# A change to a kernel

A Trainium2 kernel in raw Bass. Each change is traced through the code before it is run; then its result is given, and at the end why.

## The inputs

From the reference program:

~~~python
D_MODEL = 1024
BATCH = 1
SEQ = 512
DEPTH = 2
N_MIXERS = 2
N_CONV = (DEPTH + 1) // 2
N_ATTN = DEPTH // 2
CONV_WIDTH = 31
N_HEADS = 16
HEAD_DIM = D_MODEL // N_HEADS
BLOCK_Q = 128
PEER_HEADS = 8
PEER_DQ = 256
PEER_DQH = PEER_DQ // 2
N_KEYS = 128
N_EXPERTS = N_KEYS * N_KEYS
PEER_TOPK = 16
PEER_CHUNK = 128
ADA_CHUNKS = 6
EPS = 1e-6
kernel_name = 'hybrid_conv_stickbreak_peer_adaln'
_drawn_inputs = setup_inputs
def setup_inputs(seed: int = 0) -> dict:
    key = jax.random.key(seed)
    ks = jax.random.split(key, 24)
    D = D_MODEL
    n = jax.random.normal
    f = jnp.float32
    inv = D ** -0.5
    return {
        'x': n(ks[0], (BATCH, SEQ, D), f),
        'c': n(ks[1], (BATCH, D), f),
        'ada_w': n(ks[2], (DEPTH, D, ADA_CHUNKS * D), f) * (0.5 * inv),
        'ada_b': n(ks[3], (DEPTH, ADA_CHUNKS * D), f) * 0.01,
        'norm_mix_g': 1.0 + 0.02 * n(ks[4], (DEPTH, D), f),
        'norm_ffn_g': 1.0 + 0.02 * n(ks[5], (DEPTH, D), f),
        'cv_w_in': n(ks[6], (N_CONV, D, 2 * D), f) * inv,
        'cv_b_in': n(ks[7], (N_CONV, 2 * D), f) * 0.01,
        'cv_w_dw': n(ks[8], (N_CONV, CONV_WIDTH, D), f) * CONV_WIDTH ** -0.5,
        'cv_b_dw': n(ks[9], (N_CONV, D), f) * 0.01,
        'cv_ln_g': 1.0 + 0.02 * n(ks[10], (N_CONV, D), f),
        'cv_ln_b': n(ks[11], (N_CONV, D), f) * 0.01,
        'cv_w_out': n(ks[12], (N_CONV, D, D), f) * inv,
        'cv_b_out': n(ks[13], (N_CONV, D), f) * 0.01,
        'sb_w_qkv': n(ks[14], (N_ATTN, D, 3 * N_HEADS * HEAD_DIM), f) * inv,
        'sb_w_o': n(ks[15], (N_ATTN, N_HEADS * HEAD_DIM, D), f) * (N_HEADS * HEAD_DIM) ** -0.5,
        'pk_w_q': n(ks[16], (DEPTH, D, PEER_HEADS * PEER_DQ), f) * inv,
        'pk_keys': n(ks[17], (DEPTH, PEER_HEADS, 2, N_KEYS, PEER_DQH), f) * PEER_DQH ** -0.5,
        'pk_u': n(ks[18], (DEPTH, N_EXPERTS, D), f) * inv,
        'pk_v': n(ks[19], (DEPTH, N_EXPERTS, D), f),
        'final_g': 1.0 + 0.02 * n(ks[20], (D,), f),
    }
def setup_inputs(seed=0):
    import zlib
    import numpy as np
    out = dict(_drawn_inputs(seed))
    spreads = {}
    factors = {'norm_mix_g': 2.736,
     'cv_b_in': 4.221,
     'cv_b_dw': 3.205,
     'cv_ln_g': 2.922,
     'cv_ln_b': 4.126,
     'cv_b_out': 3.014,
     'final_g': 2.939}
    for name, (base, spread) in spreads.items():
        noise = np.random.default_rng([zlib.crc32(name.encode()), seed]).standard_normal(out[name].shape)
        drawn = base * np.exp(spread * noise) if base else spread * noise
        out[name] = __import__('jax').numpy.asarray(drawn.astype(out[name].dtype))
    for name, factor in factors.items():
        out[name] = (out[name] * factor).astype(out[name].dtype)
    return out
~~~

## The kernel

This version passes the check below. Parts that the changes do not touch are left out, as marked.

~~~python
from contextlib import ExitStack, contextmanager
import concourse.bass as bass
from concourse import mybir
F32 = mybir.dt.float32
I32 = mybir.dt.int32
U32 = mybir.dt.uint32
U16 = mybir.dt.uint16
BF16 = mybir.dt.bfloat16
ALU = mybir.AluOpType
ACT = mybir.ActivationFunctionType
AX = mybir.AxisListType
P = 128
D = 1024
SEQ = 512
DEPTH = 2
KB = D // P
TILES = SEQ // P
HALF = 2 * P
WIDTH = 31
HEADS = 16
HD = D // HEADS
PAIRS = HEADS // 2
PH = 8
NK = 128
TOPK = 16
PICKS = PH * TOPK
# ... lines 27 to 31 left out
NC = 256
CHUNK = KB * NC
UR = 8
VR = 4
BATCH = 8
BATCHES = PICKS // BATCH
ROUNDS = 2
ROUND = NK // ROUNDS
GROUP = 8
GROUPS = HALF // GROUP
SPARE = 2
QUAD = 4
PER_BATCH = NK // (2 * BATCHES)
# ... lines 45 to 52 left out
STRIP = 32
STRIPS = P // STRIP
# ... lines 55 to 60 left out
CHAIN = ([("glu", 0, h, i) for h in range(2) for i in range(8)] +
# ... lines 62 to 75 left out
OF_ADA = {_a: _n for _n, _a in enumerate(ADA)}
SH1, SC1, G1, SH2, SC2, G2 = range(0, ADA_CHUNKS, D // NC)
class Steps:
    def __init__(self, engine, sem, met):
        self.engine, self.sem, self.met, self.count, self.static = engine, sem, met, 0, 0
    def apart(self):
        self.engine.sem_inc(self.met, 1)
    def __call__(self, instruction):
        instruction.then_inc(self.sem, 1)
        self.count = self.count + 1
        self.static += 1
        self.engine.wait_ge(self.sem, self.count)
    def behind(self, instruction):
        instruction.then_inc(self.sem, 1)
        self.engine.wait_ge(self.sem, self.count)
        self.count = self.count + 1
        self.static += 1
    def free(self, instruction):
        instruction.then_inc(self.sem, 1)
        self.count = self.count + 1
        self.static += 1
# ... lines 97 to 106 stand in the diff
assert GROUP * ROUND <= 512 and BATCHES % 2 == 0 and SPARE * QUAD == GROUP and QUAD * ROUND == HALF
def build(nc, a, out):
    with ExitStack() as ctx:
        def sb(name, shape, dt=F32):
            return ctx.enter_context(nc.sbuf_tensor(name, shape, dt))
        def ps(name):
            return ctx.enter_context(nc.psum_tensor(name, [P, 512], F32))
        def sem(name):
            return ctx.enter_context(nc.semaphore(name))
        x = sb("x", [P, TILES, D])
        mod_rows = sb("mod_rows", [P, 3 * D])
        g1_row = mod_rows[:, 0:D]
        g2_row = sb("g2_row", [P, D])
        u_rows = sb("u_rows", [P, UR, D])
        v_rows = sb("v_rows", [P, VR, D])
        weights = sb("weights", [P, 2, CHUNK])
        h_rows = sb("h_rows", [P, 2, D])
        h_t = sb("h_t", [P, KB, HALF])
        scratch = sb("scratch", [P, 3 * D])
        region = sb("region", [P, (SPARE + ROUND) * HALF])
# ... lines 127 to 132 left out
        ident = sb("ident", [P, P])
# ... lines 134 to 142 left out
        iota_keys = sb("iota_keys", [P, NK])
# ... lines 144 to 158 left out
        gate_max = sb("gate_max", [P, 2, 2, PH])
        gate_sum = sb("gate_sum", [P, 2, 2, PH])
        gate_inv = sb("gate_inv", [P, 2, 2, PH])
        xn = scratch[:, 0:D]
        qs = scratch[:, D:2 * D].rearrange("p (s n) -> p s n", s=2)
        y_tmps = scratch[:, 2 * D:3 * D].rearrange("p (c n) -> p c n", c=2)
        y_tmp = scratch[:, 2 * D + 512:3 * D]
        hot2 = scratch[:, 0:2 * GROUP * NK].rearrange("p (s t n) -> p s t n", s=2, t=GROUP)
        hot1 = scratch[:, 2 * GROUP * NK:2 * GROUP * (NK + ROUND)].rearrange("p (s t n) -> p s t n", s=2, t=GROUP)
# ... lines 168 to 173 stand in the diff
               [u_rows[:, i:i + 2, :].rearrange("p r n -> p (r n)") for i in range(0, UR, 2)] + ada_slots)
        sub_keys = u_rows[:, 0:2, :].rearrange("p r n -> p (r n)")
        scores = [u_rows[:, 2:6, :].rearrange("p r n -> p (r n)").rearrange("p (t n) -> p t n", t=2),
                  v_rows[:, 0:4, :].rearrange("p r n -> p (r n)").rearrange("p (t n) -> p t n", t=2)]
        h_w = u_rows[:, 6:8, :].rearrange("p r n -> p (r n)").rearrange("p (k t) -> p k t", k=KB)
        columns_of = [h_t, h_w]
        keys_t = region[:, 0:4096].rearrange("p (k t) -> p k t", k=KB)
        values = region[:, 4096:8192].rearrange("p (t n) -> p t n", t=TILES)
        q_t = region[:, 8192:10240].rearrange("p (k t) -> p k t", k=KB)
        room = [[region[:, 10240 + i * 2048:10240 + (i + 1) * 2048] for i in range(3)],
                [r.rearrange("p r n -> p (r n)") for r in (u_rows[:, 2:4, :], v_rows[:, 0:2, :], u_rows[:, 4:6, :])]]
        beta_of, stay_of = ([r[i].rearrange("p (e t n) -> p e t n", e=2, t=2) for r in room] for i in (0, 2))
        a_t_of = [r[1].rearrange("p (e j q) -> p e j q", e=2, q=HALF) for r in room]
        PAST = WIDTH - 1
        LONG = PAST + SEQ
        u_t = region[:, 0:KB * LONG].rearrange("p (k t) -> p k t", k=KB)
        c_ts = [region[:, 4336 + i * 2048:6384 + i * 2048].rearrange("p (k t) -> p k t", k=KB) for i in range(2)]
        ln_rstd = region[:, 8432:8688]
        b_out_row = region[0:1, 8704:9728]
        c_sq = region[:, 12800:14848].rearrange("p (k t) -> p k t", k=KB)
        final_row = region[:, 0:1024]
        rank_room = [region[:, 10240:12288], u_rows[:, 2:4, :].rearrange("p r n -> p (r n)")]
        chosen_of = [r[:, 1024:1536].bitcast(BF16).rearrange("p (k n) -> p k n", k=TOPK) for r in rank_room]
        gates_0 = region[:, SPARE * HALF:].rearrange("p (i t) -> p i t", t=HALF)
        gates_1 = region[:, 0:ROUND * HALF].rearrange("p (q i r) -> p q i r", i=ROUND, r=QUAD)
        out_e = [ps(f"out_e{i}") for i in range(4)]
        acc = [ps("acc0"), ps("acc1")]
        mid = [ps("mid0"), ps("mid1")]
        turned = [acc[0], acc[1], mid[1]]
        UNITS = 2 * HEADS
        AFTER = FIRST
        PROJECTED = ((0, 1), (2,), (3, 4), (5,), (6, 7), (8,), (), ())
        def keys_seen(tt):
# ... lines 207 to 212 stand in the diff
            return cols[:, at:at + size] if i is None else cols[:, i + at:i + at + n]
        cols_in, b_out_in, final_in, keys_in = map(sem, ("cols_in", "b_out_in", "final_in", "keys_in"))
        x_in = [sem(f"x_in{h}") for h in range(2)]
        consts_ready = sem("consts_ready")
        weights_in = [sem(f"weights_in{i}") for i in range(2)]
        bias_in = sem("bias_in")
        now_in = [sem(f"now_in{i}") for i in range(NOW)]
        now_used = sem("now_used")
        ada_in = [sem(f"ada_in{i}") for i in range(2)]
        late_in = [sem(f"late_in{i}") for i in range(2)]
        late_used = sem("late_used")
        spare_in = [sem(f"spare_in{i}") for i in range(SPARES)]
        acc_full, acc_free, ada_used = sem("acc_full"), sem("acc_free"), sem("ada_used")
        c_silu_ready, c_pad_ready, strips_ready, ada_full, ada_ready, cols_full, rows_full, mod_ready, rows_ready, back_full = map(
            sem, ("c_silu_ready", "c_pad_ready", "strips_ready", "ada_full", "ada_ready", "cols_full", "rows_full", "mod_ready",
                  "rows_ready", "back_full"))
        root_ready, rstd_ready, xn_ready, xn_t_full, h_t_ready, h_rows_ready = map(
            sem, ("root_ready", "rstd_ready", "xn_ready", "xn_t_full", "h_t_ready", "h_rows_ready"))
        conv_ready, mean_full, centred, squared, var_full, dev_ready, normed, silu_ready = map(
            sem, ("conv_ready", "mean_full", "centred", "squared", "var_full", "dev_ready", "normed", "silu_ready"))
        scores_full, scores_ready = map(sem, ("scores_full", "scores_ready"))
# ... lines 234 to 239 stand in the diff
        u_in = [sem(f"u_in{i}") for i in range(UR)]
        v_in = [sem(f"v_in{i}") for i in range(VR)]
        u_used, v_used = sem("u_used"), sem("v_used")
        dots_ready, gelu_ready, acts_ready, x_dense, x_gather = map(
            sem, ("dots_ready", "gelu_ready", "acts_ready", "x_dense", "x_gather"))
        utab_in = [sem(f"utab_in{i}") for i in range(2)]
        vtab_in = [sem(f"vtab_in{i}") for i in range(2)]
        picks_t_full, picks_t_ready, hots_ready, hots_marked, hots_weighed, gates_full, gates_ready = map(
            sem, ("picks_t_full", "picks_t_ready", "hots_ready", "hots_marked", "hots_weighed", "gates_full", "gates_ready"))
        e_dots_full, e_gelu_ready, e_act_ready, vtab_used = map(
            sem, ("e_dots_full", "e_gelu_ready", "e_act_ready", "vtab_used"))
        act_steps, dve_steps, pool_steps = sem("act_steps"), sem("dve_steps"), sem("pool_steps")
        pool_waits_met, dve_waits_met = sem("pool_waits_met"), sem("dve_waits_met")
        last_root_ready, out_ready, stored = sem("last_root_ready"), sem("out_ready"), sem("stored")
        LAST = (2, 3, 0, 1)
        CREDIT = 2
        U_CREDIT, V_CREDIT = BATCH, BATCH
        def full(stage, l, h, i):
            return NUMBER[stage, l, h, i] + 1
        def free(stage, l, h, i):
            return CREDIT + NUMBER[stage, l, h, i] + 1
        def half_no(l, h):
            return 2 * l + h
        def norm_no(l, h, which, tt):
            return ((l * 2 + which) * 2 + (1 - h if l and not which else h)) * 2 + tt
        def normed_rows(h, which, tt):
            return h_rows[:, tt, :] if which and h else xn
        N_NORMS = 4 * 2 * DEPTH
# ... lines 268 to 273 stand in the diff
        def _(sp):
            sp.dma_start(cols[:, :], a["cols"]).then_inc(cols_in, 16)
            src = {("ada", 0): a["ada0"], ("ada", 1): a["ada1"], ("glu", 0): a["w_in"], ("out", 0): a["w_out"],
                   ("pk", 0): a["pk0"], ("qkv", 1): a["w_qkv"], ("out", 1): a["w_o"], ("pk", 1): a["pk1"]}
            def load(n):
                stage, l, h, i = CHAIN[n]
                if (stage, l, h) == ("qkv", 1, 1) and i in AHEAD:
                    sp.wait_ge(vtab_used, l * NK - 1 + n % 2)
                elif n >= 2:
# ... lines 283 to 285 left out
                sp.dma_start(weights[:, n % 2, :], src[stage, l][i, :, :]).then_inc(weights_in[n % 2], 16)
            def load_ada(l, i):
                n = OF_ADA[l, i]
                sp.wait_ge(*((ada_used, n - 1) if n >= 2 else (now_used, NOW)))
                sp.dma_start(ada_slots[n % 2], src["ada", l][i, :, :]).then_inc(ada_in[n % 2], 16)
# ... lines 291 to 297 left out
            def tables(l):
# ... lines 299 to 301 left out
                def v_in_(i, s):
                    sp.dma_start(weights[:, s, D:2 * D], a["pk_v"][bass.ds((i + l * NK) * NK, NK), :]).then_inc(vtab_in[s], 16)
# ... lines 304 to 332 left out
            for n in range(len(CHAIN)):
# ... lines 334 to 336 left out
                at = CHAIN[n]
# ... lines 338 to 345 left out
                if at[:3] == ("pk", 0, 1) and at[3] < SPARES:
                    sp.dma_start(spare_slots[at[3]], a["ada1"][ADA_CHUNKS - LATE - SPARES + at[3], :, :]).then_inc(spare_in[at[3]], 16)
# ... lines 348 to 354 left out
            sp.wait_ge(e_act_ready, DEPTH * NK)
# ... lines 356 to 361 left out
        def _(pool):
            steps = Steps(pool, pool_steps, pool_waits_met)
            steps(nc.gpsimd.memset(ident[:, :], 0.0))
            steps(nc.gpsimd.affine_select(out=ident[:, :], in_=ident[:, :], compare_op=ALU.not_equal, fill=1.0,
                                          base=0, pattern=[[-1, P]], channel_multiplier=1))
            steps(nc.gpsimd.memset(keep_past[:, :], 1.0))
            steps(nc.gpsimd.affine_select(out=keep_past[:, :], in_=keep_past[:, :], compare_op=ALU.is_gt, fill=0.0,
                                          base=0, pattern=[[-1, P]], channel_multiplier=1))
            steps(nc.gpsimd.memset(not_past[:, :], 0.0))
            steps(nc.gpsimd.affine_select(out=not_past[:, :], in_=not_past[:, :], compare_op=ALU.is_gt, fill=1.0,
                                          base=0, pattern=[[-1, P]], channel_multiplier=1))
            steps(nc.gpsimd.memset(ones_mean[:, :], 1.0 / D))
            steps(nc.gpsimd.iota(iota_keys[:, :], pattern=[[1, NK]], base=0, channel_multiplier=0,
# ... lines 375 to 378 left out
            def stage_indices(q, b, par, dst):
                steps(nc.gpsimd.tensor_copy(idx_now[:, dst, par, :], pick_idx[:, q % 2, bass.ds(b * BATCH, BATCH)]))
            def u_row(q, b, par, r):
                pool.wait_ge(u_used, (b + q * BATCHES) * BATCH + (r + 1 + U_CREDIT - UR))
                steps.apart()
                nc.gpsimd.indirect_dma_start(u_rows[:, r, :], None, a["pk_u"], bass.IndirectOffsetOnAxis(
                    ap=idx_now[:, 0, par, r:r + 1], axis=0)).then_inc(u_in[r], 16)
            def v_row(q, b, par, r):
                pool.wait_ge(v_used, (b + q * BATCHES) * BATCH + (r + 1 + V_CREDIT - VR))
                steps.apart()
                nc.gpsimd.indirect_dma_start(v_rows[:, r % VR, :], None, a["pk_v"], bass.IndirectOffsetOnAxis(
                    ap=idx_now[:, 1, par, r:r + 1], axis=0)).then_inc(v_in[r % VR], 16)
            def indices(q, b, par, dst):
                pool.wait_ge(*((u_used, (b + q * BATCHES) * BATCH + (1 + U_CREDIT - BATCH)) if dst == 0 else
# ... lines 393 to 406 stand in the diff
                nc.gpsimd.iota(iota_places, pattern=[[1, TOPK], [0, 4 * TOPK]], base=0, channel_multiplier=0,
                               allow_small_or_imprecise_dtypes=True).then_inc(iota_ready, 1)
            def look_up(l, h, head):
                number = PK[l, h] + head
                tt_op, ts_op, copy = nc.gpsimd.tensor_tensor, nc.gpsimd.tensor_scalar, nc.gpsimd.tensor_copy
                chosen = chosen_of[h]
                here = slice(head * TOPK, (head + 1) * TOPK)
                pool.wait_ge(found, number + 1)
                steps(copy(top_f[:, :, :, :], top_i[:, number % 3]))
                for tc in range(4):
                    lists = chosen[:, :, tc * TOPK:(tc + 1) * TOPK]
                    steps.free(tt_op(lists, lists, top_f[:, tc // 2, tc % 2, :].unsqueeze(2).to_broadcast([P, TOPK, TOPK]), ALU.mult))
                steps.settle()
                left = TOPK
                while left > 2:
                    left //= 2
                    steps(tt_op(chosen[:, 0:left], chosen[:, 0:left], chosen[:, left:2 * left], ALU.add))
                steps(tt_op(best_of[:, :, :, :].rearrange("p t c i -> p (t c i)"), chosen[:, 0], chosen[:, 1], ALU.add))
                if h:
                    steps(ts_op(pre_idx[:, :, :], best_of[:, :, 0, :], float(NK), float(l * NK * NK), ALU.mult, ALU.add))
# ... lines 427 to 431 left out
            def mask_past(pair):
                for e in range(2):
                    for tt in range(2):
                        pool.wait_ge(sigs_ready, UNITS + 4 * pair + 2 * e + tt + 1)
                        n = keys_seen(tt)
                        for rows, fill in ((stay_of, 1.0), (beta_of, 0.0)):
                            own = rows[pair % 2][:, e, tt, n - P:n]
                            last = nc.gpsimd.affine_select(out=own, in_=own, compare_op=ALU.is_gt, fill=fill, base=0,
                                                           pattern=[[-1, P]], channel_multiplier=1)
                        last.then_inc(masked, 1)
            for q in range(2 * DEPTH):
                if q % 2 == 0:
                    l = q // 2
                    number_places(l)
                    for h in range(2):
                        for head in range(PH):
                            if (l, h, head) == (1, 0, AFTER):
# ... lines 449 to 459 stand in the diff
                both(q, BATCHES - 1, 1, (q + 1, 0) if q % 2 == 0 else None)
        @block.tensor
        def _(pe):
            pe.sem_inc(acc_free, CREDIT)
            pe.sem_inc(scores_ready, CREDIT)
            pe.sem_inc(gates_ready, CREDIT)
            pe.sem_inc(gates_full, CREDIT)
            pe.wait_ge(consts_ready, 1)
            def chunk_in(stage, l, h, i):
# ... lines 469 to 471 left out
                return weights[:, n % 2, :], acc[m % 2]
# ... lines 473 to 512 left out
            def ada_chunk(n, chunk, to, first):
                window = STRIP - 1 - n
                for k in range(KB):
                    at = k % STRIPS * STRIP
# ... lines 517 to 520 left out
            def beside(stage, l, h, i):
                for layer, n in BESIDE.get((stage, l, h, i), ()):
                    at = OF_ADA[layer, n]
                    pe.wait_ge(ada_in[at % 2], 16 * (at // 2 + 1))
                    ada_chunk(n, ada_slots[at % 2], out_e[1 - layer], n == (0 if layer else NOW)).then_inc(ada_used, 1)
# ... lines 526 to 571 left out
            def score(l, h, i, bank=None):
# ... lines 573 to 576 left out
                for tt in range(2):
                    for c in range(2):
                        at = tt * 2 * NK + c * NK
                        last = nc.tensor.matmul(to[:, at:at + NK], qs[:, i % 2, c * HALF + tt * P:c * HALF + (tt + 1) * P],
                                                sub_keys[:, i * (2 * NK) + c * NK:i * (2 * NK) + (c + 1) * NK], start=True, stop=True)
                last.then_inc(scores_full, 1)
# ... lines 583 to 706 left out
            def peer(l):
                pe.wait_ge(scores_ready, PK[l, 1] + PH + CREDIT)
                pe.wait_ge(looked_up, PK[l, 0] + PH)
                pe.wait_ge(picks_ready, 4 * l + 2)
                pe.wait_ge(ada_ready, 3)
                pe.wait_ge(h_rows_ready, 2 * l + 2)
# ... lines 713 to 739 stand in the diff
                                                start=True, stop=True)
                    last.then_inc(gates_full, 1)
                def u_block(pair, s):
                    pe.wait_ge(utab_in[s], pair * 16 + (dense_no(l, 0) // 2 + 1) * 16)
                    n = pair * 2 + (dense_no(l, 0) + s)
                    if type(n) is not int or n >= 2:
                        pe.wait_ge(e_gelu_ready, n - 1)
                    for k in range(KB):
                        last = nc.tensor.matmul(acc[s][:, 0:HALF], weights[:, s, k * P:(k + 1) * P], h_t[:, k, :],
                                                start=k == 0, stop=k == KB - 1)
                    last.then_inc(e_dots_full, 1)
                def v_block(pair, s, stop=False):
                    pe.wait_ge(vtab_in[s], pair * 16 + (dense_no(l, 0) // 2 + 1) * 16)
                    pe.wait_ge(e_act_ready, pair * 2 + (dense_no(l, 0) + s + 1))
                    for tt in range(2):
                        for c in range(2):
                            last = nc.tensor.matmul(out_e[2 * tt + c][:, :], e_act[:, s, tt * P:(tt + 1) * P],
# ... lines 757 to 765 stand in the diff
                    for n in range(2):
                        u_block(i * 2 + n, 1)
                        gates_group(i + GROUPS // 2, n)
                        v_block(i * 2 + n, 0)
                        u_block(i * 2 + (n + 1), 0)
                        v_block(i * 2 + n, 1)
                with pe.Fori((ROUNDS - 1) * ROUND // 2, NK // 2 - 1) as pair:
# ... lines 773 to 775 left out
                u_block(NK // 2 - 1, 1)
                v_block(NK // 2 - 1, 0)
                v_block(NK // 2 - 1, 1, True)
            pe.wait_ge(c_pad_ready, 1)
            for i in range(NOW):
                pe.wait_ge(now_in[i], 16)
                ada_chunk(i, now[i], out_e[0], i == 0).then_inc(now_used, 1)
                if i >= NOW - 2:
                    first_turn(i - (NOW - 2))
            ada_bias_in(0, out_e[0])
# ... lines 786 to 825 left out
            for n in range(LATE):
                pe.wait_ge(late_in[n % 2], 16 * (n // 2 + 1))
                ada_chunk(ADA_CHUNKS - LATE + n, weights[:, n % 2, :], out_e[0], False).then_inc(late_used, 1)
# ... lines 829 to 856 left out
        def _(act):
# ... lines 858 to 861 left out
            def roots(h, t, ready=lambda tt: None):
# ... lines 863 to 865 left out
                nc.scalar.activation(root[:, h, :], sumsq[:, h, :], ACT.Sqrt, scale=1.0 / D, bias=eps_col[:, :]).then_inc(root_ready, 1)
            def scaled(h, which, tt):
                nc.scalar.activation(normed_rows(h, which, tt), x[:, 2 * h + tt, :], ACT.Copy, scale=rstd[:, h, tt:tt + 1]).then_inc(xn_ready, 1)
# ... lines 869 to 907 left out
            def glu(h, i):
                m = NUMBER["glu", 0, h, i]
                act.wait_ge(acc_full, full("glu", 0, h, i))
# ... lines 911 to 927 left out
            def take(h, j, kind):
                i = kind * 4 + j
                m = NUMBER["qkv", 1, h, i]
                act.wait_ge(acc_full, full("qkv", 1, h, i))
# ... lines 932 to 934 left out
                nc.scalar.activation(to, two, ACT.Copy).then_inc(acc_free, 1)
            def first_attention():
                def sigmoids(pair):
                    for e in range(2):
                        for tt in range(2):
                            n = (tt + 1) * P
                            act.wait_ge(z_full, 4 * pair + 3 + e)
                            for to, sign in ((stay_of, -1), (beta_of, 1)):
                                last = nc.scalar.activation(to[pair % 2][:, e, tt, 0:n], out_e[2 * e][:, tt * P:tt * P + n], ACT.Sigmoid,
                                                            scale=sign * HD ** -0.5)
# ... lines 945 to 953 left out
                def pair_out(pair):
                    act.wait_ge(o_full, pair + 1)
                    nc.scalar.activation(q_t[:, pair, :], mid[pair % 2][:, 0:HALF], ACT.Copy).then_inc(o_ready, 1)
# ... lines 957 to 967 left out
            def second_attention():
                def sigmoids(pair):
                    for e in range(2):
                        for tt in range(2):
                            n = keys_seen(tt)
                            act.wait_ge(z_full, UNITS + 4 * pair + 2 * tt + e + 1)
                            for to, sign in ((stay_of, -1), (beta_of, 1)):
                                last = nc.scalar.activation(to[pair % 2][:, e, tt, 0:n], out_e[2 * e + tt][:, 0:n], ACT.Sigmoid,
                                                            scale=sign * HD ** -0.5)
# ... lines 977 to 985 left out
                def pair_out(pair):
                    act.wait_ge(o_full, PAIRS + pair + 1)
                    nc.scalar.activation(q_t[:, pair, :], mid[0][:, 0:HALF], ACT.Copy).then_inc(o_ready, 1)
                act.wait_ge(looked_up, PK[1, 0] + FIRST)
# ... lines 990 to 997 left out
            def take_q(l, h, i):
                act.wait_ge(acc_full, full("pk", l, h, i))
                nc.scalar.activation(qs[:, i % 2, :], acc[NUMBER["pk", l, h, i] % 2][:, :], ACT.Copy).then_inc(acc_free, 1)
            def take_scores(l, h, i, bank=None):
                act.wait_ge(scores_full, PK[l, h] + i + 1)
# ... lines 1003 to 1005 left out
            def select(l, h, heads=range(PH), between={}):
                for i in heads:
# ... lines 1008 to 1010 left out
                    elif i != 1:
                        take_scores(l, h, max(i - 1, 0))
                    if i in between:
                        between[i]()
                if not (l and h):
                    take_scores(l, h, heads[-1])
            def take_back(l, tt):
                act.wait_ge(back_full, 2 * l + tt + 1)
                for c in range(2):
                    last = nc.scalar.activation(h_rows[:, tt, c * 512:(c + 1) * 512], out_e[2 + c][:, :], ACT.Copy)
# ... lines 1021 to 1023 left out
                    j = 2 * half_no(l, h) + tt
                    act.wait_ge(best_ready, j + 1)
                    nc.scalar.activation(pick_gate[:, h, tt, :], pick_gate[:, h, tt, :], ACT.Exp).then_inc(exp_ready, 1)
            def row_gelu(q, b):
                act.wait_ge(dots_ready, b + (q * BATCHES + 1))
                at = bass.ds(b * BATCH, BATCH)
# ... lines 1030 to 1044 stand in the diff
                        act.wait_ge(e_act_ready, i * 4 + (dense_no(l, 0) + 2 * s + 1))
# ... lines 1046 to 1066 stand in the diff
                    def blocks(b):
                        for n in range(PER_BATCH):
                            act.wait_ge(e_dots_full, b * PER_BATCH + (dense_no(l, g) + n + 1))
                            nc.scalar.activation(e_act[:, n % 2, :], acc[n % 2][:, 0:HALF], ACT.Gelu).then_inc(e_gelu_ready, 1)
                            if g == 0 and n % 2:
                                take_gates(1, b, n // 2)
                    with act.Fori(0, BATCHES - 1) as b:
                        blocks(b)
                        row_gelu(q, b + 1)
                    blocks(BATCHES - 1)
                    if g == 0:
                        row_gelu(q + 1, 0)
            def ada(part):
                act.wait_ge(ada_full, part + 1)
                nc.scalar.activation(ada_rows[:, :], out_e[part % 2][:, 0:NC], ACT.Copy).then_inc(ada_ready, 1)
# ... lines 1082 to 1148 left out
        def _(dve):
            steps = Steps(dve, dve_steps, dve_waits_met)
            tt_op, ts_op = nc.vector.tensor_tensor, nc.vector.tensor_scalar
# ... lines 1152 to 1168 left out
            def residual(l, h, i):
                m = NUMBER["out", l, h, i]
                dve.wait_ge(acc_full, full("out", l, h, i))
                dve.wait_ge(acc_free, free("out", l, h, i) - 1)
                at = slice(i * NC, (i + 1) * NC)
                both = y_tmp[:, :].rearrange("p (t n) -> p t n", t=2)
# ... lines 1175 to 1177 left out
                tt_op(to, to, both, ALU.add).then_inc(acc_free, 1)
# ... lines 1179 to 1197 left out
            wide = [P, KB // 2, HALF]
# ... lines 1199 to 1209 left out
            def attention(h):
                def head_weights(head, par, e):
                    keys = [(2 * h + tt + 1) * P for tt in range(2)]
                    stay, beta = stay_of[par], beta_of[par]
                    for tt, n in enumerate(keys):
                        if h:
                            dve.wait_ge(masked, head * 2 + (tt + 1))
                            continue
                        dve.wait_ge(sigs_ready, head * 2 + (tt + 1))
                        own = slice(n - P, n)
# ... lines 1220 to 1225 left out
                    for tt, n in enumerate(keys):
                        if tt:
                            steps.settle()
                        tt_op(beta[:, e, tt, 0:n - 1], beta[:, e, tt, 0:n - 1], stay[:, e, tt, 1:n], ALU.mult).then_inc(a_ready, 1)
# ... lines 1230 to 1242 left out
            def choose(h, number):
                if number:
                    dve.wait_ge(looked_up, number)
                if number % (2 * PH) == 0:
                    dve.wait_ge(iota_ready, number // (2 * PH) + 1)
                steps.behind(tt_op(chosen_of[h], place_i[:, :, :, :].rearrange("p t c i -> p (t c i)").unsqueeze(1)
                                   .to_broadcast([P, TOPK, 4 * TOPK]), iota_places, ALU.is_equal))
            def rank(l, h, head, between=None, marked=False):
# ... lines 1251 to 1261 left out
                def list_(tt, c):
                    at = head * (2 * NK) + c * NK
# ... lines 1264 to 1269 left out
                dve.wait_ge(scores_ready, number + 1 + CREDIT)
# ... lines 1271 to 1325 left out
            def u_dot(q, b, r):
                dve.wait_ge(u_in[r], (b + q * BATCHES) * 16 + 16)
                stt_op(out=u_rows[:, r, :], in0=u_rows[:, r, :], scalar=1.0, in1=h_rows[:, q % 2, :], op0=ALU.mult, op1=ALU.mult,
                       accum_out=dots[:, bass.ds(b * BATCH + r, 1)]).then_inc(u_used, 1)
            def dots_done(q, b):
                dve.wait_ge(u_used, (b + q * BATCHES) * BATCH + (BATCH + U_CREDIT))
                dve.sem_inc(dots_ready, 1)
            def weigh(q, b):
                dve.wait_ge(gelu_ready, b + (q * BATCHES + 1))
                at = bass.ds(b * BATCH, BATCH)
                tt_op(acts[:, at], acts[:, at], pick_gate[:, 1, q % 2, at], ALU.mult).then_inc(acts_ready, 1)
                dve.wait_ge(acts_ready, b + (q * BATCHES + 1))
            def v_add(q, b, r):
                n = (b + q * BATCHES) * BATCH + r
                dve.wait_ge(v_in[r % VR], (b + q * BATCHES) * (16 * BATCH // VR) + 16 * (r // VR + 1))
                dve.wait_ge(v_used, n + V_CREDIT)
                stt_op(out=y[:, :], in0=v_rows[:, r % VR, :], scalar=acts[:, bass.ds(b * BATCH + r, 1)], in1=y[:, :],
                       op0=ALU.mult, op1=ALU.add).then_inc(v_used, 1)
            def add_gather(g, c):
                half = slice(c * 512, (c + 1) * 512)
                steps(tt_op(y_tmp[:, :], y[:, half], g2_row[:, half], ALU.mult))
                steps(tt_op(x[:, 2 + g, half], x[:, 2 + g, half], y_tmp[:, :], ALU.add))
            def peer(l):
                dve.wait_ge(picks_t_ready, l + 1)
                def hots(i, s):
                    dve.wait_ge(gates_full, i * 2 + ((l * ROUNDS + 1) * GROUPS + s + 1))
                    tokens = bass.ds(i * (2 * GROUP) + s * GROUP, GROUP)
                    wide = [P, GROUP, ROUND]
                    full = [P, GROUP, NK]
                    steps.free(tt_op(hot1[:, s, :, :], iota_keys[:, ROUND:2 * ROUND].unsqueeze(1).to_broadcast(wide),
                                     pick_t[:, 0, tokens].unsqueeze(2).to_broadcast(wide), ALU.is_equal))
                    steps.behind(tt_op(hot2[:, s, :, :], iota_keys[:, :].unsqueeze(1).to_broadcast(full),
# ... lines 1358 to 1384 stand in the diff
                    steps(nc.vector.memset(y[:, :], 0.0))
                    dve.wait_ge(gates_ready, (l * ROUNDS + g + 1) * GROUPS + CREDIT)
                    def four(b, after):
                        weigh(q, b)
                        for n in range(PER_BATCH):
                            e_now = e_act[:, n % 2, :]
                            if g == 0:
                                gate = region[:, bass.ds(b * (PER_BATCH * HALF) + (SPARE + n) * HALF, HALF)]
                            else:
                                gate = gates_1[:, :, bass.ds(b * PER_BATCH + n, 1), :]
                                e_now = e_now.rearrange("p (q r) -> p q r", r=QUAD).unsqueeze(2)
                            dve.wait_ge(e_gelu_ready, b * PER_BATCH + (dense_no(l, g) + n + 1))
                            tt_op(e_now, e_now, gate, ALU.mult).then_inc(e_act_ready, 1)
                            if g == 0 and n % 2 == 0:
                                hots(b, n // 2)
                            for r in range(n * BATCH // PER_BATCH, (n + 1) * BATCH // PER_BATCH):
                                if after:
                                    u_dot(*after, r)
                                v_add(q, b, r)
                        if after:
# ... lines 1405 to 1409 left out
                    dve.wait_ge(gates_full, (l + 1) * ROUNDS * GROUPS + CREDIT)
# ... lines 1411 to 1413 left out
            def add_dense(l, tt):
                dve.wait_ge(vtab_used, (l + 1) * NK)
                for c in range(2):
                    steps.behind(tt_op(y_tmps[:, c, :], out_e[2 * tt + c][:, :], g2_row[:, c * 512:(c + 1) * 512], ALU.mult))
                for c in range(2):
                    half = slice(c * 512, (c + 1) * 512)
# ... lines 1420 to 1424 left out
            nc.vector.tensor_copy(c_pad[:, :, STRIP - 1:STRIP], c_act[:, :].unsqueeze(2)).then_inc(c_pad_ready, 1)
# ... lines 1426 to 1508 left out
            for n, t in enumerate(LAST):
                dve.wait_ge(last_root_ready, n + 1)
                steps(nc.vector.reciprocal(rstd[:, t // 2, t % 2:t % 2 + 1], root[:, t // 2, t % 2:t % 2 + 1]))
                stt_op(out=x[:, t, :], in0=x[:, t, :], scalar=rstd[:, t // 2, t % 2:t % 2 + 1], in1=final_row, op0=ALU.mult,
                       op1=ALU.mult).then_inc(out_ready, 1)
# ... lines 1514 to 1549 left out
~~~

## The check

Each version is built for the chip and then run in the instruction-level simulator with its race detector on. The run must end, and the outputs must be finite and agree with the reference within bounds. A version can fail by a data race, a semaphore race, a deadlock, NaN or inf, wrong values, a read of memory that it has not written, or a refusal by the build. The simulator fills memory that was never written with NaN and refuses most reads of bytes that still belong to an earlier tile.

## Change 1, to the kernel above

~~~diff
--- before.py
+++ after.py
@@ -97,10 +97,10 @@
     def settle(self):
         self.engine.wait_ge(self.sem, self.count)
     @contextmanager
-    def loop(self, times, per):
+    def loop(self, times, per, start=0):
         base, static = self.count, self.static
-        with self.engine.Fori(0, times) as i:
-            self.count = i * per + base
+        with self.engine.Fori(start, start + times) as i:
+            self.count = i * per + (base - start * per)
             yield i
             assert self.static - static == per, (self.static - static, per)
         self.count, self.static = base + times * per, static + times * per
@@ -168,6 +168,8 @@
         y = mod_rows[:, 0:D]
         pick_t = mod_rows[:, D:D + 3 * HALF].rearrange("p (m t) -> p m t", m=3)
         e_act = mod_rows[:, 2 * D:2 * D + 2 * HALF].rearrange("p (s t) -> p s t", s=2)
+        pool_hot2 = mod_rows[:, 2 * D:3 * D].rearrange("p (t n) -> p t n", t=GROUP)
+        pool_hot1 = region[:, 0:GROUP * ROUND].rearrange("p (t n) -> p t n", t=GROUP)
         ada_slots = [v_rows[:, i:i + 2, :].rearrange("p r n -> p (r n)") for i in range(0, VR, 2)]
         spare_slots = [region[:, at:at + CHUNK] for at in (0, 2048, 4336, 6384, 12800, 14848)]
         now = ([weights[:, i, :] for i in range(2)] +
@@ -207,6 +209,7 @@
             return (2 + tt + 1) * P
         first_banks = [mid, [acc[1], out_e[3]]]
         first_turned = [out_e[2:4], acc]
+        turned_picks = [out_e[0][:, 0:HALF], out_e[0][:, HALF:2 * HALF], out_e[1][:, 0:HALF]]
         mean, var = out_e[1][:, 0:HALF], out_e[2][:, 0:HALF]
         def col(name, i=None, n=1):
             at, size = COLS[name]
@@ -234,6 +237,7 @@
         found, looked_up, best_ready, exp_ready, picks_ready = map(
             sem, ("found", "looked_up", "best_ready", "exp_ready", "picks_ready"))
         masked = sem("masked")
+        pool_hots_ready = sem("pool_hots_ready")
         iota_ready = sem("iota_ready")
         z_full, sigs_ready, a_ready, a_t_full, a_t_ready, o_full, o_ready = map(
             sem, ("z_full", "sigs_ready", "a_ready", "a_t_full", "a_t_ready", "o_full", "o_ready"))
@@ -268,6 +272,15 @@
         PK = {(l, h): half_no(l, h) * 8 for l in range(DEPTH) for h in range(2)}
         quarters = [slice(0, KB // 2), slice(KB // 2, KB)]
         block = ctx.enter_context(nc.Block())
+        FOURTH = 4
+        ITERS = GROUPS // FOURTH
+        OWN = GROUPS - ITERS
+        def own_no(n):
+            return n // FOURTH * (FOURTH - 1) + n % FOURTH
+        def group_of(m):
+            return m // (FOURTH - 1) * FOURTH + m % (FOURTH - 1)
+        def by_pool(n):
+            return n % FOURTH == FOURTH - 1
         def dense_no(l, g, i=0):
             return (l * ROUNDS + g) * ROUND + i
         @block.sync
@@ -393,14 +406,29 @@
                                (v_used, (b + q * BATCHES) * BATCH + (1 + V_CREDIT - BATCH))))
                 steps.apart()
                 stage_indices(q, b, par, dst)
-            def both(q, b, par, after):
+            def both(q, b, par, after, between={}, behind_u=None):
                 indices(q, b, par, 1)
                 if after:
                     indices(*after, 1 - par, 0)
                 for r in range(BATCH):
                     if after:
                         u_row(*after, 1 - par, r)
+                    if r == VR and behind_u:
+                        behind_u()
                     v_row(q, b, par, r)
+                    if r in between:
+                        between[r]()
+            def fourth_hots(l, j):
+                n = j * FOURTH + FOURTH - 1
+                if j:
+                    pool.wait_ge(gates_full, l * ROUNDS * GROUPS + CREDIT + n - FOURTH + 1)
+                else:
+                    pool.wait_ge(picks_t_ready, l + 1)
+                for t in range(GROUP):
+                    key_1, key_2, gate = (pick_t[:, m, n * GROUP + t:n * GROUP + t + 1] for m in range(3))
+                    nc.gpsimd.tensor_scalar(pool_hot2[:, t, :], iota_keys[:, :], key_2, None, ALU.is_equal)
+                    last = nc.gpsimd.tensor_scalar(pool_hot1[:, t, :], iota_keys[:, 0:ROUND], key_1, gate, ALU.is_equal, ALU.mult)
+                last.then_inc(pool_hots_ready, 1)
             def number_places(l):
                 if l:
                     pool.wait_ge(v_used, 2 * l * PICKS + V_CREDIT)
@@ -449,11 +477,22 @@
                                 for pair in range(PAIRS):
                                     mask_past(pair)
                             look_up(l, h, head)
-                    pool.wait_ge(scores_full, PK[l, 1] + 8)
-                    indices(q, 0, 0, 0) if q else stage_indices(q, 0, 0, 0)
-                    for r in range(BATCH):
+                            if h and head == PH - 3:
+                                pool.wait_ge(scores_full, PK[l, 1] + PH)
+                                indices(q, 0, 0, 0) if q else stage_indices(q, 0, 0, 0)
+                                u_row(q, 0, 0, 0)
+                            elif h and head == PH - 2:
+                                u_row(q, 0, 0, 1)
+                    fourth_hots(l, 0)
+                    for r in (2, 3, 4):
                         u_row(q, 0, 0, r)
-                with steps.loop(BATCHES // 2 - 1, 4) as i:
+                    fourth_hots(l, 1)
+                    for r in (5, 6, 7):
+                        u_row(q, 0, 0, r)
+                    fourth_hots(l, 2)
+                    both(q, 0, 0, (q, 1), {r: lambda r=r: fourth_hots(l, r + 3) for r in range(VR)}, lambda: fourth_hots(l, ITERS - 1))
+                    both(q, 1, 1, (q, 2))
+                with steps.loop(BATCHES // 2 - 1 - (q % 2 == 0), 4, int(q % 2 == 0)) as i:
                     for par in range(2):
                         both(q, i * 2 + par, par, (q, i * 2 + (par + 1)))
                 both(q, BATCHES - 2, 0, (q, BATCHES - 1))
@@ -713,27 +752,29 @@
                 for m in range(3):
                     for tt in range(2):
                         src = pick_key[:, tt, m, :] if m < 2 else pick_gate[:, 0, tt, :]
-                        at = m * HALF + tt * P
-                        last = nc.tensor.transpose(mid[at // 512][:, at % 512:at % 512 + P], src, ident[:, :])
+                        last = nc.tensor.transpose(turned_picks[m][:, tt * P:(tt + 1) * P], src, ident[:, :])
                 last.then_inc(picks_t_full, 1)
                 def clear(c):
                     nc.tensor.matmul(out_e[c][:, :], zero_row[0:1, :], zero_row[0:1, 0:1].to_broadcast([1, 512]), start=True, stop=False)
-                for c in range(3):
-                    clear(c)
-                pe.wait_ge(picks_t_ready, l + 1)
-                def first_gates(i, s):
-                    n = i * 2 + (l * ROUNDS * GROUPS + s)
-                    pe.wait_ge(hots_ready, n + 1)
-                    pe.wait_ge(hots_weighed, i * 2 + (l * GROUPS + s + 1))
-                    pe.wait_ge(gates_ready, n + 1)
+                clear(2)
+                def first_gates(n):
+                    m = own_no(n)
+                    if by_pool(n):
+                        pe.wait_ge(pool_hots_ready, l * ITERS + n // FOURTH + 1)
+                        ones, twos = pool_hot1, pool_hot2
+                    else:
+                        pe.wait_ge(hots_ready, l * (OWN + GROUPS) + m + 1)
+                        pe.wait_ge(hots_weighed, l * OWN + m + 1)
+                        ones, twos = hot1[:, m % 2], hot2[:, m % 2]
+                    pe.wait_ge(gates_ready, l * ROUNDS * GROUPS + n + 1)
                     for t in range(GROUP):
                         first = t if t < GROUP // 2 else t - 1
-                        last = nc.tensor.matmul(first_banks[s][t // 4][:, t % 4 * NK:(t % 4 + 1) * NK], hot2[:, s, t, :],
-                                                hot1[:, s, first:first + 2, :].rearrange("p t n -> p (t n)"), start=True, stop=True)
+                        last = nc.tensor.matmul(first_banks[n % 2][t // 4][:, t % 4 * NK:(t % 4 + 1) * NK], twos[:, t, :],
+                                                ones[:, first:first + 2, :].rearrange("p t n -> p (t n)"), start=True, stop=True)
                     last.then_inc(gates_full, 1)
                 def gates_group(i, s):
                     n = i * 2 + (l * ROUNDS * GROUPS + s)
-                    pe.wait_ge(hots_ready, n + 1)
+                    pe.wait_ge(hots_ready, i * 2 + (l * ROUNDS * GROUPS + s + 1 - (l + 1) * ITERS))
                     pe.wait_ge(gates_ready, n + 1)
                     for t in range(GROUP):
                         last = nc.tensor.matmul(mid[s][:, t * ROUND:(t + 1) * ROUND], hot2[:, s, t, :], hot1[:, s, t, :],
@@ -757,9 +798,11 @@
                                                     weights[:, s, D + c * 512:D + (c + 1) * 512], start=False, stop=stop)
                     last.then_inc(vtab_used, 1)
                 u_block(0, 0)
-                with pe.Fori(0, GROUPS // 2) as i:
-                    for s in range(2):
-                        first_gates(i, s)
+                for n in range(GROUPS):
+                    first_gates(n)
+                pe.wait_ge(picks_t_ready, l + 1)
+                for c in range(2):
+                    clear(c)
                 pe.wait_ge(gates_ready, (l * ROUNDS + 1) * GROUPS + CREDIT)
                 clear(3)
                 with pe.Fori(0, ROUND // 4) as i:
@@ -1030,15 +1073,15 @@
                 nc.scalar.activation(acts[:, at], dots[:, at], ACT.Gelu).then_inc(gelu_ready, 1)
             def peer(l):
                 act.wait_ge(picks_t_full, l + 1)
-                nc.scalar.activation(pick_t[:, 0:2, :].rearrange("p m t -> p (m t)"), mid[0][:, :], ACT.Copy)
-                nc.scalar.activation(pick_t[:, 2, :], mid[1][:, 0:HALF], ACT.Copy).then_inc(picks_t_ready, 1)
+                nc.scalar.activation(pick_t[:, 2, :], turned_picks[2], ACT.Copy)
+                nc.scalar.activation(pick_t[:, 0:2, :].rearrange("p m t -> p (m t)"), out_e[0][:, :], ACT.Copy).then_inc(picks_t_ready, 1)
                 exps(l, 1)
                 def take_gates(g, i, s):
                     act.wait_ge(gates_full, i * 2 + ((l * ROUNDS + g) * GROUPS + s + 1 + CREDIT))
                     if g == 0:
                         for c, bank in enumerate(first_banks[s]):
                             last = nc.scalar.activation(
-                                gates_0[:, :, bass.ds(i * (2 * GROUP) + s * GROUP + c * (GROUP // 2), GROUP // 2)],
+                                gates_0[:, :, (2 * i + s) * GROUP + c * (GROUP // 2):(2 * i + s) * GROUP + (c + 1) * (GROUP // 2)],
                                 bank[:, :].rearrange("p (t i) -> p i t", i=NK)[:, c * ROUND:(c + 1) * ROUND, :], ACT.Copy)
                         last.then_inc(gates_ready, 1)
                     else:
@@ -1046,21 +1089,20 @@
                         nc.scalar.activation(gates_1[:, bass.ds(i * (2 * SPARE) + s * SPARE, SPARE), :, :],
                                              mid[s][:, :].rearrange("p (q r i) -> p q i r", q=SPARE, r=QUAD), ACT.Copy
                                              ).then_inc(gates_ready, 1)
-                def weigh_hots(i, s):
-                    act.wait_ge(hots_marked, i * 2 + (l * GROUPS + s + 1))
+                def weigh_hots(m):
+                    act.wait_ge(hots_marked, l * OWN + m + 1)
                     for t in range(GROUP // 2, GROUP):
-                        last = nc.scalar.activation(hot1[:, s, t, :], hot1[:, s, t, :], ACT.Copy,
-                                                    scale=pick_t[:, 2, bass.ds(i * (2 * GROUP) + (s * GROUP + t), 1)])
+                        token = group_of(m) * GROUP + t
+                        last = nc.scalar.activation(hot1[:, m % 2, t, :], hot1[:, m % 2, t, :], ACT.Copy,
+                                                    scale=pick_t[:, 2, token:token + 1])
                     last.then_inc(hots_weighed, 1)
                 act.wait_ge(picks_t_ready, l + 1)
-                for s in range(2):
-                    weigh_hots(0, s)
-                with act.Fori(0, GROUPS // 2 - 1) as i:
-                    for s in range(2):
-                        take_gates(0, i, s)
-                        weigh_hots(i + 1, s)
-                for s in range(2):
-                    take_gates(0, GROUPS // 2 - 1, s)
+                for m in range(2):
+                    weigh_hots(m)
+                for n in range(GROUPS):
+                    take_gates(0, n // 2, n % 2)
+                    if not by_pool(n) and own_no(n) + 2 < OWN:
+                        weigh_hots(own_no(n) + 2)
                 row_gelu(2 * l, 0)
                 for g in range(ROUNDS):
                     q = 2 * l + g
@@ -1358,27 +1400,26 @@
                                        pick_t[:, 1, tokens].unsqueeze(2).to_broadcast(full), ALU.is_equal))
                     tt_op(hot1[:, s, :, :], hot1[:, s, :, :], pick_t[:, 2, tokens].unsqueeze(2).to_broadcast(wide), ALU.mult
                           ).then_inc(hots_ready, 1)
-                def first_hots(i, s):
-                    dve.wait_ge(gates_full, i * 2 + (l * ROUNDS * GROUPS + s + 1))
-                    tokens = bass.ds(i * (2 * GROUP) + s * GROUP, GROUP)
-                    own = bass.ds(i * (2 * GROUP) + s * GROUP, GROUP // 2)
+                def first_hots(m):
+                    n, s = group_of(m), m % 2
+                    dve.wait_ge(gates_full, l * ROUNDS * GROUPS + (n + 1 if m < 2 else group_of(m - 2) + 1 + CREDIT))
+                    tokens = slice(n * GROUP, (n + 1) * GROUP)
+                    own = slice(n * GROUP, n * GROUP + GROUP // 2)
                     wide, full, half = [P, GROUP, ROUND], [P, GROUP, NK], [P, GROUP // 2, ROUND]
                     tt_op(hot1[:, s, :, :], iota_keys[:, 0:ROUND].unsqueeze(1).to_broadcast(wide),
-                          pick_t[:, 0, tokens].unsqueeze(2).to_broadcast(wide), ALU.is_equal).then_inc(hots_marked, 1)
+                          turned_picks[0][:, tokens].unsqueeze(2).to_broadcast(wide), ALU.is_equal).then_inc(hots_marked, 1)
                     tt_op(hot2[:, s, :, :], iota_keys[:, :].unsqueeze(1).to_broadcast(full),
-                          pick_t[:, 1, tokens].unsqueeze(2).to_broadcast(full), ALU.is_equal)
-                    dve.wait_ge(hots_marked, i * 2 + (l * GROUPS + s + 1))
+                          turned_picks[1][:, tokens].unsqueeze(2).to_broadcast(full), ALU.is_equal)
+                    dve.wait_ge(hots_marked, l * OWN + m + 1)
                     mine = hot1[:, s, 0:GROUP // 2, :]
-                    tt_op(mine, mine, pick_t[:, 2, own].unsqueeze(2).to_broadcast(half), ALU.mult).then_inc(hots_ready, 1)
+                    tt_op(mine, mine, turned_picks[2][:, own].unsqueeze(2).to_broadcast(half), ALU.mult).then_inc(hots_ready, 1)
                 dve.wait_ge(h_rows_ready, 2 * l + 2)
-                pairs = GROUPS // 2 // BATCH
-                for r in range(BATCH):
-                    with dve.Fori(r * pairs, (r + 1) * pairs) as i:
-                        for s in range(2):
-                            first_hots(i, s)
-                    if r == 0:
+                for j in range(ITERS):
+                    for m in range(j * (FOURTH - 1), (j + 1) * (FOURTH - 1)):
+                        first_hots(m)
+                    if j == 0:
                         softmax(l, 1)
-                    u_dot(2 * l, 0, r)
+                    u_dot(2 * l, 0, j)
                 dots_done(2 * l, 0)
                 for g in range(ROUNDS):
                     q = 2 * l + g
~~~

### Trace

1. The hunks in diff order:
   - `Steps.loop` gains `start`.
   - New views `pool_hot2` (`mod_rows` 2D:3D) and `pool_hot1` (`region` 0:512).
   - `turned_picks` views in `out_e[0]` and the first half of `out_e[1]`.
   - New semaphore `pool_hots_ready`.
   - `FOURTH`=4, `ITERS`=8, `OWN`=24 and the maps `own_no`, `group_of`, `by_pool`.
   - Pool: `both` takes hooks, `fourth_hots` is new, and u-row gathers 0 and 1 move into the look-up loop.
   - PE: picks are transposed into `out_e`, `clear(0)` and `clear(1)` move behind the first gates, and `first_gates` is unrolled.
   - ACT: `pick_t` is copied from `out_e`, and `weigh_hots` is unrolled over own groups.
   - DVE: `first_hots` reads PSUM and covers 24 groups.

2. `loop` with start 1 and times 6. At i=1, `i * per + (base - start * per)` is base; at i=6 it is base+20. Each `both` with `after` makes two `steps` calls, so `per` 4 still matches. `fourth_hots` uses no `steps`. Even q: b=0 and 1 are static, i=1..6 gives b=2..13, then come 14 and 15. Odd q: i=0..6 gives 0..13. Every batch appears once and the parities alternate.

3. Group maps. n%4==3 goes to Pool; the others give m=0..23. `group_of(0..5)` is 0,1,2,4,5,6 and `group_of(23)` is 30. `own_no(30)` is 23. The two maps are inverses on own groups.

4. Are the `hots_ready` totals consistent? Each layer makes 24 in the first round and 32 in `hots`, 56 in all. First round: `l * (OWN + GROUPS) + m + 1`. Second round: its first call has i=16, s=0, so 32+64l+1-8(l+1) = 56l+25, exactly the next one. `hots_weighed` and `hots_marked` make 24 a layer on both sides, and `pool_hots_ready` makes 8.

5. DVE slot reuse. `first_hots(2)` waits 64l + group_of(0)+1+2 = 64l+3, the credit plus group 0 done. m=3 waits 64l+4, group 1. m=23 waits for group_of(21)=28. For m=0,1 in layer 1 the waits are 65 and 66 of 66; the last slot-0 user is group 62, covered by 65. Second round: `hots` s=0 waits 64l+33, groups 0..30, while slot 0 was last read in group 29. Slot 1 waits for all 32.

6. Does PE overwrite PSUM picks still in use? The transposes write `out_e[0]` and `out_e[1]` where the old code issued `clear(0..2)` directly behind the transposes with no further wait. Its guards (`ada_ready`, `h_rows_ready`, `scores_ready`) are all printed ahead of the transposes and remain. `clear(0)` and `clear(1)` now follow `first_gates(30)`, which waited for `hots_ready` 56l+24, put on the last `mine` operation reading `turned_picks[2]`. The Trainium skill states that VectorE is strict FIFO, so earlier PSUM reads precede that count. ACT's reads are covered by `pe.wait_ge(picks_t_ready, l + 1)`. `v_block` comes later, after the start=True clears.

7. Bank collisions, ACT against DVE: DVE's `peer` opens with `dve.wait_ge(picks_t_ready, l + 1)`, and that increment sits on ACT's second copy, the `out_e[0]` one; the `out_e[1]` copy stands before it in ACT's FIFO. While DVE reads banks `out_e[0]` and `out_e[1]`, PE writes `out_e[2]`, `acc[0]`, `mid`, `acc[1]` and `out_e[3]`, and ACT drains only `first_banks`. There is no shared bank.

8. Operand legality: each `first_hots` op has one SBUF and one PSUM tensor input, fitting the one-PSUM-input rule of the Trainium skill. Pool's `fourth_hots` touches only SBUF: `iota_keys`, `pick_t` columns as scalars, and the two views. Transposes are fp32 into [P,128] pieces; each of the three picks lies in one bank.

9. Are the Pool view bytes free? `pool_hot1` ends at 512 and `gates_0` begins at SPARE*HALF=512. `gates_1` is first written after ACT took all 32 first groups, so PE has finished with it. `spare_slots[0]` covers region 0:2048. PE's `peer` is printed and has no ada read, and it waits `ada_ready` 3 before the transposes; Pool waits for `picks_t_ready`, downstream of those. `pool_hot2` overlaps `e_act`, whose first Gelu follows all `take_gates(0,..)`. No other view covers `mod_rows` at 2D:3D.

10. Single buffer across Pool groups: j=1 has n=7 and waits 64l+2+7-4+1 = 64l+6, which is group 3 done. j=7 has n=31 and waits 64l+30, group 27. Only the last of 16 Pool operations increments. Could an earlier write be open? Each Q7 core takes its instructions in order and an instruction completes only when all eight are done, so the last completion covers the others. They write disjoint pieces and read nothing just written by Pool.

11. Rows 0 and 1 gathered after look-ups 5 and 6. These rows hold `sub_keys`; `scores_full` PK+PH closes PE's reads. `chosen_of[1]` is in rows 2:4, gathered only after head 7. The index source `pick_idx` for b=0 covers picks 0..7, all head 0; its writing lines are left out, but heads advance in order. Could the wait at head 5 hang? Head 7's score needs two earlier banks drained; `choose` asks only for look-ups before its own number, and Pool has finished 0..5. The ACT and PE lines between are partly left out; the printed ones show no need for look-up 6.

12. Deadlock inside the gates. DVE does m=3j..3j+2, then `u_dot(2l,0,j)`. Pool order: hots 0; rows 2–4; hots 1; rows 5–7; hots 2; then `both`. `indices` needs u_dot 0, after m=2, which needs group 0: reachable. r=0: next-batch row 0 needs u_dot 0; v_row 0 waits r+5 = 5 against credit 8; hots 3 needs group 11, so m≤8, behind u_dot 1, whose row is in. r=3: hots 6 needs group 23, m≤17, behind u_dot 4. r=4: the u row needs u_dot 4, m≤14, whose wait is group 16, using Pool hots 0..3. Then hots 7 needs group 27, behind u_dot 5.

13. v_row 4 waits 9, the first `v_add`, which lies after all gates. Is hots 7 stuck behind it? `if r == VR and behind_u:` stands before `v_row`, so all 32 groups can finish first.

14. ACT: after `take_gates(n=1)` it stands in `weigh_hots(3)`, needing `first_hots(3)`, behind `softmax` and u_dot 0. `exps(l, 1)` was issued earlier on ACT, and group 1 has been taken. PE group 2 needs `gates_ready` 64l+3, already given. The last weigh is m=23 after n=29 (own 22 gives 24, skipped; own 21 at n=28 gives 23), and n=28 precedes PE's need at n=30.

15. Weighing: slots, credits, totals and PSUM lifetimes agree. The riskiest new access is DVE reading picks in `out_e[0]` and `out_e[1]` until the clears, closed by `hots_ready` in `first_gates(30)`; the tightest ordering is closed by `behind_u`. What remains open is the left-out look-up and score code. The forecast is a pass.

Verdict before the run: it passes the check (chance of passing: 85 in 100).

### Result

The version passed the check. It also gave the right result on a Trainium2 chip.

## Why change 1 passed

A near version failed with a data race:

~~~text
PsumBankConflict: PSUM bank conflict (core 0): Activation READ(acc0) and the earlier PE WRITE(acc0) both use PSUM bank 4, partitions 0-31, and nothing orders them: the earlier instruction is PE instruction #1248 and engine Activation is only synchronized with PE instructions through #1239.
Prior Instruction I-5192 :  PE Matmult out=[dt.float32@acc0_set:[[512, 128], [1, 256]]] in=[dt.float32@h_t_set+1536:[[2048, 128], [1, 256]], dt.float32@weights_set+768:[[4096, 128], [1, 128]]] start_tensor_calc=False stop_tensor_calc=False tile_size=(128, 128) tile_position=(0, 0) 
[cut]
~~~

From that version to this one (the hunks that bear on the fault; 4 others are left out):

~~~diff
--- before.py
+++ after.py
@@ -210,5 +210,5 @@
         first_banks = [mid, [acc[1], out_e[3]]]
         first_turned = [out_e[2:4], acc]
-        turned_picks = [out_e[0][:, 0:HALF], out_e[0][:, HALF:2 * HALF], acc[0][:, HALF:2 * HALF]]
+        turned_picks = [out_e[0][:, 0:HALF], out_e[0][:, HALF:2 * HALF], out_e[1][:, 0:HALF]]
         mean, var = out_e[1][:, 0:HALF], out_e[2][:, 0:HALF]
         def col(name, i=None, n=1):
@@ -755,6 +757,5 @@
                 def clear(c):
                     nc.tensor.matmul(out_e[c][:, :], zero_row[0:1, :], zero_row[0:1, 0:1].to_broadcast([1, 512]), start=True, stop=False)
-                for c in range(1, 3):
-                    clear(c)
+                clear(2)
                 def first_gates(n):
                     m = own_no(n)
@@ -801,5 +802,6 @@
                     first_gates(n)
                 pe.wait_ge(picks_t_ready, l + 1)
-                clear(0)
+                for c in range(2):
+                    clear(c)
                 pe.wait_ge(gates_ready, (l * ROUNDS + 1) * GROUPS + CREDIT)
                 clear(3)
@@ -1387,5 +1389,5 @@
                 steps(tt_op(x[:, 2 + g, half], x[:, 2 + g, half], y_tmp[:, :], ALU.add))
             def peer(l):
-                dve.wait_ge(picks_t_full, l + 1)
+                dve.wait_ge(picks_t_ready, l + 1)
                 def hots(i, s):
                     dve.wait_ge(gates_full, i * 2 + ((l * ROUNDS + 1) * GROUPS + s + 1))
~~~

The riskiest move keeps the transposed picks in PSUM, to be copied by Activation and read by DVE while PE carries on. Behind the transposes PE issues `clear(2)`, `u_block(0, 0)` and the group matmuls. None of these writes `out_e[0]` or `out_e[1]`, so `turned_picks[2]` as `out_e[1][:, 0:HALF]` is safe there. The clears of those two banks come after `first_gates` and `pe.wait_ge(picks_t_ready, l + 1)`. DVE's last pick read precedes the `hots_ready` count that group 30 waits for.

The near version put that pick in `acc[0][:, HALF:2 * HALF]`. The conflict is Activation READ(acc0) against a PE write whose inputs are `h_t` and `weights`, 256 columns wide. That fits `u_block(0, 0)` into `acc[s][:, 0:HALF]`; offsets 1536 and 768 both give k=6. The reader is likely the copy of `turned_picks[2]` into `pick_t`. Different columns do not help: the Trainium skill guards PSUM by bank and quadrant, and the message names bank 4, partitions 0-31. PE had no wait for that copy.

The near version also began DVE's `peer` on `picks_t_full`, leaving its pick reads unordered with Activation's copies of the same banks (the message does not report this). The passing version uses `picks_t_ready`.

The trace in hindsight. The forecast was right, and steps 6 and 7 decided it: they close the bank lifetimes with `picks_t_ready`, the late clears and the list of PE-written banks, `acc[0]` among them.

Step 14 is false where it says "The last weigh is m=23 after n=29". `own_no(28)` is 21, so m=23 is weighed after n=28; `own_no(29)` is 22 and 24 is not below `OWN`. The step's own parenthesis has the right value, and its conclusion stands.

Step 9 overstates when it says "PE's `peer` is printed": lines 773 to 775 of it are left out. They stand behind all the first gates.

Step 11 rested partly on left-out score and `pick_idx` lines. The passing run settles the simulator doubts there, and the reported chip run gave the right result.

To carry over. When operands are moved into a PSUM bank to be read for longer, list every PE write issued to that whole bank, whatever its columns, until the last reader on each engine. Check also that two reading engines are ordered on the bank.
